# A change to a kernel

A Trainium2 kernel in raw Bass. Each change is traced through the code before it is run; then its result is given, and at the end why.

## The inputs

From the reference program:

~~~python
D_MODEL = 1024
BATCH = 1
SEQ = 2048
DEPTH = 1
D_MIX = D_MODEL
DN_WIDTH = D_MIX // 2
DN_HEADS = 4
DN_HEAD_DIM = DN_WIDTH // DN_HEADS
DN_CONV = 4
DN_CHUNK = 64
CF_WIDTH = D_MIX - DN_WIDTH
CF_KERNEL = 31
IN_COLS = 4 * DN_WIDTH + 2 * DN_HEADS + 2 * CF_WIDTH
N_GROUPS = 8
EXPERTS_PER_GROUP = 8
N_EXPERTS = N_GROUPS * EXPERTS_PER_GROUP
TOP_K = 2
D_EXPERT = D_MODEL // 2
MOE_BLOCK = 128
EPS = 1e-6
N_MOD = 6
kernel_name = "hybrid_deltanet_conformer_hmoe_block"
F32 = jnp.float32
_drawn_inputs = setup_inputs
def setup_inputs(seed: int = 0) -> dict:
    key = jax.random.key(seed)
    ks = jax.random.split(key, 32)
    L, D = DEPTH, D_MODEL
    nrm = lambda k, shape, s: jax.random.normal(k, shape, F32) * s
    gain = lambda k, shape: 1.0 + 0.02 * jax.random.normal(k, shape, F32)
    dt = jnp.exp(jax.random.uniform(ks[7], (L, DN_HEADS), F32) * (math.log(0.1) - math.log(1e-3)) + math.log(1e-3))
    return {
        "x": nrm(ks[0], (BATCH, SEQ, D), 1.0),
        "c": nrm(ks[1], (BATCH, D), 1.0),
        "w_ada": nrm(ks[2], (L, D, N_MOD * D), 0.5 * D ** -0.5),
        "b_ada": nrm(ks[3], (L, N_MOD * D), 0.02),
        "norm_pre_mix": gain(ks[4], (L, D)),
        "norm_post_mix": gain(ks[5], (L, D)),
        "w_in": nrm(ks[6], (L, D, IN_COLS), D ** -0.5),
        "dn_conv_w": nrm(ks[8], (L, DN_CONV, 3 * DN_WIDTH), DN_CONV ** -0.5),
        "dn_a_log": jnp.log(jax.random.uniform(ks[9], (L, DN_HEADS), F32, 1.0, 16.0)),
        "dn_dt_bias": dt + jnp.log(-jnp.expm1(-dt)),
        "dn_norm_w": gain(ks[10], (L, DN_HEAD_DIM)),
        "cf_pw1_b": nrm(ks[11], (L, 2 * CF_WIDTH), 0.02),
        "cf_dw_w": nrm(ks[12], (L, CF_KERNEL, CF_WIDTH), CF_KERNEL ** -0.5),
        "cf_dw_b": nrm(ks[13], (L, CF_WIDTH), 0.02),
        "cf_ln_w": gain(ks[14], (L, CF_WIDTH)),
        "cf_ln_b": nrm(ks[15], (L, CF_WIDTH), 0.02),
        "w_out": nrm(ks[16], (L, D_MIX, D), D_MIX ** -0.5),
        "norm_pre_ffn": gain(ks[17], (L, D)),
        "norm_post_ffn": gain(ks[18], (L, D)),
        "w_router_group": nrm(ks[19], (L, D, N_GROUPS), D ** -0.5),
        "b_router_group": nrm(ks[20], (L, N_GROUPS), 0.01),
        "w_router_expert": nrm(ks[21], (L, D, N_EXPERTS), D ** -0.5),
        "b_router_expert": nrm(ks[22], (L, N_EXPERTS), 0.01),
        "w_gate": nrm(ks[23], (L, N_EXPERTS, D, D_EXPERT), D ** -0.5),
        "w_up": nrm(ks[24], (L, N_EXPERTS, D, D_EXPERT), D ** -0.5),
        "w_down": nrm(ks[25], (L, N_EXPERTS, D_EXPERT, D), D_EXPERT ** -0.5),
    }
def setup_inputs(seed=0):
    import zlib
    import numpy as np
    out = dict(_drawn_inputs(seed))
    spreads = {}
    factors = {'cf_ln_b': 2.693, 'norm_post_ffn': 8.0, 'b_router_expert': 2.887}
    for name, (base, spread) in spreads.items():
        noise = np.random.default_rng([zlib.crc32(name.encode()), seed]).standard_normal(out[name].shape)
        drawn = base * np.exp(spread * noise) if base else spread * noise
        out[name] = __import__('jax').numpy.asarray(drawn.astype(out[name].dtype))
    for name, factor in factors.items():
        out[name] = (out[name] * factor).astype(out[name].dtype)
    return out
~~~

## The kernel

This version passes the check below. Parts that the changes do not touch are left out, as marked.

~~~python
from contextlib import ExitStack
import numpy as np
import concourse.bass as bass
from concourse import mybir
from concourse.alu_op_type import AluOpType as ALU
P = 128
SEQ, D = 2048, 1024
NCH = SEQ // P
KD = D // P
HEADS, HD = 4, 128
DNW = HEADS * HD
CFW = D - DNW
# ... lines 13 to 19 left out
NE = NG * EPG
# ... lines 21 to 26 left out
PAIRS = NE // 2
STEPS = 2 * SEQ // HB + PAIRS
# ... lines 29 to 52 left out
def build_setup(nc, ctx, t, dram):
    with ExitStack() as own:
        def sb(name, shape, dt=F32):
            return own.enter_context(nc.sbuf_tensor(name, shape, dt))
        def sem(name):
            return t.ctx.enter_context(nc.semaphore(name))
# ... lines 59 to 64 left out
        pa = [own.enter_context(nc.psum_tensor(f"ada_ps{s}", [P, 512], F32)) for s in range(2)]
        pt = [own.enter_context(nc.psum_tensor(f"modT_ps{s}", [P, KD, P], F32)) for s in range(2)]
        params_in, rows_in, w_in_loaded = sem("params_in"), sem("rows_in"), sem("w_in_loaded")
        wa_in = [sem("wa_in0"), sem("wa_in1")]
        c_silu, c_spread, ada_ps, ada_added = sem("c_silu"), sem("c_spread"), sem("ada_ps"), sem("ada_added")
        modT_ps, modT_read, tail, decay_exp = sem("modT_ps"), sem("modT_read"), sem("setup_tail"), sem("decay_exp")
        g2_out = sem("g2_out")
        NA = 6 * D // 512
        COLS = (0, 1, 3, 4)
        block = own.enter_context(nc.Block())
# ... lines 75 to 106 left out
        def _(pe):
# ... lines 108 to 116 left out
            for q, m in enumerate(COLS):
# ... lines 118 to 151 left out
def build_mixer(nc, t, dram):
    sems = []
    with ExitStack() as own:
        def sb(name, shape, dt=F32):
            return own.enter_context(nc.sbuf_tensor(name, shape, dt))
        def sem(name):
            sems.append(nc.alloc_semaphore(name))
            return sems[-1]
# ... lines 160 to 195 left out
        def ps(name, shape):
            return own.enter_context(nc.psum_tensor(name, shape, F32))
# ... lines 198 to 204 left out
        (x_loaded, x_ss, x_var, x_rstd, xn_ready, xnT_ps, hT_ready) = map(sem, (
            "x_loaded", "x_ss", "x_var", "x_rstd", "xn_ready", "xnT_ps", "hT_ready"))
        (cfa_ps, cfb_ps, q_ps, k_ps, v_ps, z_ps, ba_ps) = map(sem, (
            "cfa_ps", "cfb_ps", "q_ps", "k_ps", "v_ps", "z_ps", "ba_ps"))
        (cfa_evac, cfb_evac, q_evac, k_evac, v_evac, z_evac) = map(sem, (
            "cfa_evac", "cfb_evac", "q_evac", "k_evac", "v_evac", "z_evac"))
        halo_dn, halo_cf, glu_done, cf_tap, dn_tap, z_ready = map(sem, (
            "halo_dn", "halo_cf", "glu_done", "cf_tap", "dn_tap", "z_ready"))
        (ba_biased, ba_neg, ba_exp, ba_ln, beta_den, softplus, g_ready, gU_ready, dec_ps, gates_ps,
         dec_exp, gates_exp, EU_ready, nbe_ready) = map(sem, (
            "ba_biased", "ba_neg", "ba_exp", "ba_ln", "beta_den", "softplus", "g_ready", "gU_ready",
            "dec_ps", "gates_ps", "dec_exp", "gates_exp", "EU_ready", "nbe_ready"))
        (qkv_act, qk_sq, kv_ps, ssq_ps, ssn_ready, rqk_ready, khat_ready, bv_ready, kw_ready, kdec_ready,
         khatT_ps, khatT_ready, kk_ps, attn_ps, KT_ready, attnT_ready) = map(sem, (
# ... lines 219 to 221 left out
        mask_done, p1_ps, p_ready, tp_ps, t_ready, pn_ps, n_ready = map(sem, (
            "mask_done", "p1_ps", "p_ready", "tp_ps", "t_ready", "pn_ps", "n_ready"))
        (wT_ps, nwT_ready, oS_ps, vn_ps, vn_ready, oa_ps, dS_ps, S_decayed, S_ready, o_step, o_ss, o_rs,
         o_gated, oT_ps, oT_ready) = map(sem, (
            "wT_ps", "nwT_ready", "oS_ps", "vn_ps", "vn_ready", "oa_ps", "dS_ps", "S_decayed", "S_ready",
            "o_step", "o_ss", "o_rs", "o_gated", "oT_ps", "oT_ready"))
        (mean_ps, xc_ready, xc_sq, var_ps, lnr_var, lnr_ready, lnd_ready, lnr_ps, cfn_ready, cf_ready) = map(sem, (
            "mean_ps", "xc_ready", "xc_sq", "var_ps", "lnr_var", "lnr_ready", "lnd_ready", "lnr_ps", "cfn_ready",
            "cf_ready"))
        (xr_loaded, mix_ps, mix_ss, mix_var, mix_rstd, mix_normed, x1_ready, x1_ss, x1_var, x1_rstd,
         h2n_ready, x1_out, h2n_out, h2T_ps, h2T_ready, lg_ps, lg_ready, lg_out, pstep, consts_set) = map(sem, (
# ... lines 233 to 239 left out
        def chunk(ap, i):
            return ap[bass.ds(i, 1)].rearrange("o p d -> (o p) d")
        ITEMS = ((COL_CFA, 1, cfa_ps, v_evac, 0), (COL_CFB, 0, cfb_ps, z_evac, 0),
                 (0, 1, q_ps, cfa_evac, 1), (DNW, 0, k_ps, cfb_evac, 1), (2 * DNW, 1, v_ps, q_evac, 1))
        block = own.enter_context(nc.Block())
# ... lines 245 to 274 left out
        def _(pe):
# ... lines 276 to 282 left out
            def project(j, first, last):
                for g in range(first, last):
# ... lines 285 to 401 left out
            def project_out(i, first, last):
                if first:
# ... lines 404 to 407 left out
                for half in range(2):
                    for k in range(first, last):
                        mm = pe.matmul(wide[:, half * 512:(half + 1) * 512], mixT[:, k, :],
                                       t.wout[:, k, half * 512:(half + 1) * 512], start=(k == HEADS), stop=(k == HEADS - 1))
                if not first:
# ... lines 413 to 425 left out
            def turn(i, before, front, ahead):
# ... lines 427 to 438 left out
                if before:
# ... lines 440 to 443 left out
                for l in range(LEVELS):
# ... lines 445 to 452 left out
                    if before and l == 1:
# ... lines 454 to 478 left out
        def _(act):
# ... lines 480 to 568 left out
            def turn(i, before, front, ahead):
                j = i + 1
                if before:
# ... lines 572 to 577 left out
                if before:
# ... lines 579 to 622 left out
        def _(pool):
            def rsqrt_row(src, mid, dst, after, var, done, j):
# ... lines 625 to 627 left out
                pool.tensor_tensor(dst, mid, hp[:, 0:1], ALU.pow).then_inc(done, 1)
# ... lines 629 to 691 left out
            def turn(i, before, front, ahead):
                j = i + 1
                if before:
                    rsqrt_row(ss1, v1, rs1, mix_ss, mix_var, mix_rstd, i - 1)
                keys(i)
                if before:
# ... lines 698 to 725 left out
        def _(dve):
# ... lines 727 to 747 left out
            def cf_rounds(j, first, last):
                for r in range(first, last):
# ... lines 750 to 897 left out
            o2_ready, o_scaled = sem("o2_ready"), sem("o_scaled")
            def turn(i, before, front, ahead):
                j = i + 1
                keys(i)
                if front:
                    front_halo(j)
                if before:
                    post(i - 1)
                khats(i)
                ln_center(i)
                if before:
                    h2(i - 1)
                scores(i)
                ln_eps(i)
                for l in range(LEVELS):
                    r = 4 * (l - 1)
                    level_p(i, l)
                    if front and l > 0:
                        cf_rounds(j, r, r + 2)
                    level_t(i, l)
                    level_n(i, l)
                    if l == 0 and front:
                        front_glu(j)
                    if l == 1:
                        ln_scale(i)
                    if l == 2 and before:
                        logits(i - 1)
                    if front and 0 < l < LEVELS - 1:
                        cf_rounds(j, r + 2, r + 4)
                if ahead:
                    front_xn(i + 2)
                if front:
                    dn_conv(j, 0, q_evac)
                    dn_conv(j, 1, k_evac)
                output(i)
                if front:
                    dn_conv(j, 2, v_evac)
                gate(i)
                if front:
                    front_ba(j)
                    cf_rounds(j, 22, 26)
                    front_g(j)
                    cf_rounds(j, 26, CFT)
                    front_nbe(j)
            front_xn(0)
            front_halo(0)
            front_glu(0)
            cf_rounds(0, 0, CFT)
            dn_conv(0, 0, q_evac)
            dn_conv(0, 1, k_evac)
            dn_conv(0, 2, v_evac)
            front_xn(1)
            front_ba(0)
            front_g(0)
            front_nbe(0)
            turn(0, False, True, True)
            with dve.Fori(1, NCH - 2) as i:
                turn(i, True, True, True)
            turn(NCH - 2, True, True, False)
            turn(NCH - 1, True, False, False)
            post(NCH - 1)
            h2(NCH - 1)
# ... lines 960 to 970 stand in the diff
    with ExitStack() as own:
        def sb(name, shape, dt=F32):
            return own.enter_context(nc.sbuf_tensor(name, shape, dt))
        def sem(name):
            return t.ctx.enter_context(nc.semaphore(name))
        lg = sb("lg_all", [P, NCH, NR])
        ids0 = sb("ids0", [P, NCH, 2], I32)
        io8 = sb("io8", [P, 2, NG])
        iop = sb("iop", [P, 1])
        gm, gs, m1, m2, ix, ew, dk = (sb(n, [P, NCH]) for n in ("gm", "gs", "m1", "m2", "ix", "ew", "dk"))
        ge, eq, ohg, sel, oh1, oh2, sel2 = (sb(n, [P, NCH, NG]) for n in ("ge", "eq", "ohg", "sel", "oh1", "oh2", "sel2"))
        M1, M2, MM, CC, V = (sb(n, [P, NCH, NG, EPG]) for n in ("M1", "M2", "MM", "CC", "V"))
        tot, keyrow, cmp_, perm, base_of, diag, base = (
            sb(n, [P, NE]) for n in ("tot", "keyrow", "cmp", "perm", "base_of", "base_diag", "base"))
        rkc = sb("rank_consts", [P, 2 * NE + 1])
        keycol, rankcol, nbcol, basecol = (sb(n, [P, 1]) for n in ("keycol", "rankcol", "nbcol", "basecol"))
        nbi = sb("nbi", [P, 1], I32)
        starts = sb("starts", [P, PAIRS + 1])
        di, rowi, stepi = (sb(n, [P, NCH], I32) for n in ("di", "rowi", "stepi"))
        dest = sb("dest", [P, NCH, 2], U32)
        fill = sb("fill", [P, STEPS + 2], U32)
        rk = own.enter_context(nc.psum_tensor("rank_ps", [P, NCH * NE], F32))
        ip = own.enter_context(nc.psum_tensor("info_ps", [P, 512], F32))
        cb = own.enter_context(nc.psum_tensor("count_ps", [P, 512], F32))
        cn, ccol, nbr, basr = cb[:, 0:NE], cb[0:NE, NE:NE + 1], cb[:, 2 * NE:3 * NE], cb[:, 3 * NE:4 * NE]
        loaded, step, shifted, gexp, need_e2, e2, m_ready, rank_ps, perm_ready, order_ps, diag_ready, base_ps = map(
            sem, ("route_in", "route_step", "group_shifted", "group_exp", "gap_ready", "gap_exp", "choices_ready",
                  "rank_ps", "perm_ready", "order_ps", "diag_ready", "base_ps"))
        filled, dest_ready, scattered, table_in = map(sem, ("filled", "dest_ready", "scattered", "table_in"))
        fill_set, info_ready, ready = sem("fill_set"), sem("info_ready"), sem("route_ready")
        block = own.enter_context(nc.Block())
        @block.sync
        def _(sp):
            sp.dma_start(lg[:], dram["lg"].rearrange("t p e -> p t e")).then_inc(loaded, 16)
            sp.dma_start(ids0[:], dram["ids"]).then_inc(loaded, 16)
            sp.dma_start(io8[:], dram["io8"]).then_inc(loaded, 16)
            sp.dma_start(iop[:], dram["iop"]).then_inc(loaded, 16)
            sp.dma_start(rkc[:], dram["rkc"]).then_inc(loaded, 16)
            sp.wait_ge(fill_set, 1)
# ... lines 1010 to 1016 stand in the diff
        @block.gpsimd
        def _(pool):
            pool.memset(fill[:], FREE_ROW).then_inc(fill_set, 1)
            pool.wait_ge(filled, 16)
            pool.wait_ge(dest_ready, 2)
            for n in range(NCH):
                for k in range(2):
                    pool.indirect_dma_start(
                        out=dram["table"], out_offset=bass.IndirectOffsetOnAxis(ap=dest[:, n, k:k + 1], axis=0),
                        in_=ids0[:, n, k:k + 1].bitcast(U32), in_offset=None).then_inc(scattered, 16)
            pool.wait_ge(scattered, 16 * 2 * NCH)
        @block.scalar
        def _(act):
            act.wait_ge(shifted, 1)
            act.activation(ge[:], ge[:], ACT.Exp).then_inc(gexp, 1)
            act.wait_ge(need_e2, 1)
            act.activation(ew[:], ew[:], ACT.Exp).then_inc(e2, 1)
        @block.tensor
        def _(pe):
            pe.wait_ge(m_ready, 1)
            mmv = MM[:].rearrange("p t g e -> p (t g e)")
            ccv = CC[:].rearrange("p t g e -> p (t g e)")
            pe.matmul(cn, t.cst[:, C_ONE, :], tot[:], start=True, stop=True)
            pe.matmul(ccol, tot[:], t.cst[:, C_ONE, 0:1], start=True, stop=True).then_inc(rank_ps, 1)
            for half in range(2):
                c = slice(half * 512, half * 512 + 512)
                pe.matmul(rk[:, c], t.cst[:, C_US, :], mmv[:, c], start=True, stop=False)
                mm = pe.matmul(rk[:, c], t.cst[:, C_ONE, :], ccv[:, c], start=False, stop=True)
            mm.then_inc(rank_ps, 1)
            pe.wait_ge(perm_ready, 1)
            pe.matmul(nbr, nbcol[0:NE, :].to_broadcast([NE, P]), perm[0:NE, :], start=True, stop=True)
            pe.matmul(ip[0:1, 0:NE], iop[0:NE, :], perm[0:NE, :], start=True, stop=True).then_inc(order_ps, 1)
            pe.wait_ge(diag_ready, 1)
            pe.matmul(basr, t.cst[0:NE, C_ONE, :], diag[0:NE, :], start=True, stop=True).then_inc(base_ps, 1)
        @block.vector
        def _(dve):
            count = [0]
            def then(ins):
                count[0] += 1
                ins.then_inc(step, 1)
                dve.wait_ge(step, count[0])
            def onehot(values, top, out):
                then(dve.tensor_tensor(eq[:], values, over_cols(top, NG), ALU.is_equal))
                then(dve.scalar_tensor_tensor(eq[:], eq[:], -64.0, over_heads(io8[:, 1, :], NCH), ALU.mult, ALU.add))
                then(dve.tensor_reduce(ix[:], eq[:], AXX, ALU.min))
                then(dve.tensor_tensor(out, over_heads(io8[:, 0, :], NCH), over_cols(ix[:], NG), ALU.is_equal))
            dve.wait_ge(loaded, 80)
            G = lg[:, :, 0:NG]
            E = lg[:, :, NG:NR].rearrange("p t (g e) -> p t g e", g=NG)
            then(dve.tensor_reduce(gm[:], G, AXX, ALU.max))
            dve.tensor_tensor(ge[:], G, over_cols(gm[:], NG), ALU.subtract).then_inc(shifted, 1)
            onehot(G, gm[:], ohg[:])
            ohg4 = ohg[:].unsqueeze(3).to_broadcast([P, NCH, NG, EPG])
            then(dve.tensor_tensor(V[:], E, ohg4, ALU.mult))
            then(dve.tensor_reduce(sel[:], V[:].rearrange("p t g e -> p t e g"), AXX, ALU.add))
            then(dve.tensor_reduce(m1[:], sel[:], AXX, ALU.max))
            onehot(sel[:], m1[:], oh1[:])
            then(dve.scalar_tensor_tensor(sel2[:], oh1[:], -1e30, sel[:], ALU.mult, ALU.add))
            then(dve.tensor_reduce(m2[:], sel2[:], AXX, ALU.max))
# ... lines 1076 to 1090 left out
            then(dve.tensor_copy(nbcol[0:NE, :], nbi[0:NE, :]))
            then(dve.tensor_scalar(cmp_[0:NE, :], keyrow[0:NE, :], keycol[0:NE, :], None, ALU.is_gt))
            then(dve.tensor_reduce(rankcol[0:NE, :], cmp_[0:NE, :], AXX, ALU.add))
            then(dve.memset(starts[:, 0:1], 0.0))
            dve.tensor_scalar(perm[0:NE, :], rkc[0:NE, NE:2 * NE], rankcol[0:NE, :], None,
                              ALU.is_equal).then_inc(perm_ready, 1)
            dve.wait_ge(order_ps, 1)
            dve.wait_ge(perm_ready, 1)
            then(dve.tensor_tensor_scan(starts[:, 1:], t.cst[:, C_ONE, 0:PAIRS], nbr.rearrange("p (r s) -> p s r", s=2)[:, 0, :],
                                        0.0, ALU.mult, ALU.add))
            dve.tensor_copy(r.info[0:1, 0:NE], ip[0:1, 0:NE]).then_inc(info_ready, 1)
            dve.tensor_copy(r.info[0:1, NE:], starts[0:1, :]).then_inc(info_ready, 1)
            bo = base_of[0:NE, :].rearrange("p (r s) -> p r s", s=2)
            for side in range(2):
                then(dve.tensor_scalar(bo[:, :, side], starts[0:NE, 0:PAIRS], float(HB), float(side * SIDE), ALU.mult,
                                       ALU.add))
            then(dve.tensor_tensor(base_of[0:NE, :], base_of[0:NE, :], perm[0:NE, :], ALU.mult))
            then(dve.tensor_reduce(basecol[0:NE, :], base_of[0:NE, :], AXX, ALU.add))
            dve.tensor_scalar(diag[0:NE, :], t.cst[0:NE, C_ID, 0:NE], basecol[0:NE, :], None,
                              ALU.mult).then_inc(diag_ready, 1)
            dve.wait_ge(base_ps, 1)
            then(dve.tensor_copy(base[:], basr))
            dve.wait_ge(rank_ps, 2)
            v3 = V[:].rearrange("p t g e -> p t (g e)")
            then(dve.tensor_tensor(v3, rk[:].rearrange("p (t e) -> p t e", t=NCH), over_heads(base[:], NCH), ALU.add))
            for k, M in enumerate((M1, M2)):
                then(dve.tensor_tensor(M[:], M[:], V[:], ALU.mult))
                then(dve.tensor_reduce(dk[:], M[:].rearrange("p t g e -> p t (g e)"), AXX, ALU.add))
                then(dve.tensor_copy(di[:], dk[:]))
                then(dve.tensor_scalar(rowi[:], di[:], HB - 1, None, ALU.bitwise_and))
                then(dve.tensor_scalar(stepi[:], di[:], SIDE - 1, None, ALU.bitwise_and))
                then(dve.tensor_scalar(stepi[:], stepi[:], 6, None, ALU.logical_shift_right))
                then(dve.tensor_scalar(di[:], di[:], 13, None, ALU.logical_shift_right))
                then(dve.scalar_tensor_tensor(rowi[:], di[:], float(HB), rowi[:], ALU.mult, ALU.add))
                dve.scalar_tensor_tensor(dest[:, :, k], rowi[:], float(STEPS + 2), stepi[:], ALU.mult,
                                         ALU.add).then_inc(dest_ready, 1)
                dve.wait_ge(dest_ready, k + 1)
            dve.wait_ge(gexp, 1)
            then(dve.tensor_reduce(gs[:], ge[:], AXX, ALU.add))
            dve.wait_ge(e2, 1)
            then(dve.scalar_tensor_tensor(gs[:], ew[:], 1.0, gs[:], ALU.add, ALU.mult))
            then(dve.reciprocal(r.wts[:, :, 0], gs[:]))
            then(dve.tensor_tensor(r.wts[:, :, 1], r.wts[:, :, 0], ew[:], ALU.mult))
            dve.wait_ge(info_ready, 2)
            dve.wait_ge(table_in, 16)
            dve.tensor_scalar(r.tok[:].bitcast(I32), r.ids[:].bitcast(I32), 1, None,
                              ALU.logical_shift_right).then_inc(ready, 1)
            dve.wait_ge(ready, 1)
def build_experts(nc, r, t, dram):
    with ExitStack() as own:
        def sb(name, shape, dt=F32):
            return own.enter_context(nc.sbuf_tensor(name, shape, dt))
        def sem(name):
            return t.ctx.enter_context(nc.semaphore(name))
        wdn = sb("wdn", [P, SLOTS, KE, D])
        xg, xT = sb("xg", [P, D]), sb("xT", [P, KD, P])
        hs, hT = sb("hid", [P, DE]), sb("hidT", [P, KE, P])
        y = sb("y", [P, D])
        gcol, scol = sb("gather_rows", [P, 1], U32), sb("scatter_rows", [P, 1], U32)
        gate, up = (own.enter_context(nc.psum_tensor(n, [P, DE], F32)) for n in ("gate_ps", "up_ps"))
# ... lines 1151 to 1157 stand in the diff
            "up_done", "silu_done", "hid_ready", "hidT_done", "hidT_ready", "y0_done", "y1_done", "y0_ready",
            "y1_ready"))
        y_done, y_ready = (y0_done, y1_done), (y0_ready, y1_ready)
        ident = t.cst[:, C_ID, :]
        sides = (slice(0, HB), slice(HB, P))
        def start_of(eng, pair):
            return eng.value_load(r.info[0:1, bass.ds(pair + NE, 1)], min_val=0, max_val=STEPS)
        def steps_of(eng):
            return eng.value_load(r.info[0:1, NE + PAIRS:NE + PAIRS + 1], min_val=2 * SEQ // P, max_val=STEPS)
        block = own.enter_context(nc.Block())
        @block.sync
        def _(sp):
# ... lines 1170 to 1200 stand in the diff
            def gather(s):
                pool.wait_ge(x_in, 16 * s)
                pool.wait_ge(xT_ps, 2 * s)
                pool.tensor_copy(gcol[:], r.tok[:, bass.ds(s, 1)]).then_inc(gcol_set, 1)
                pool.wait_ge(gcol_set, s + 1)
                pool.wait_ge(cleared, 1)
                pool.indirect_dma_start(out=xg[:], out_offset=None, in_=dram["h2"],
                                        in_offset=bass.IndirectOffsetOnAxis(ap=gcol[:], axis=0),
                                        bounds_check=s + (SEQ - 1), oob_is_err=False).then_inc(x_in, 16)
            def scatter(s):
                pool.wait_ge(y_out, 16 * s)
                pool.tensor_copy(scol[:], r.ids[:, bass.ds(s, 1)]).then_inc(scol_set, 1)
                pool.wait_ge(scol_set, s + 1)
                pool.wait_ge(y0_ready, s + 1)
                pool.wait_ge(y1_ready, s + 1)
                pool.wait_ge(cleared, 1)
                pool.indirect_dma_start(out=dram["y"], out_offset=bass.IndirectOffsetOnAxis(ap=scol[:], axis=0),
                                        in_=y[:], in_offset=None,
                                        bounds_check=s + (2 * SEQ - 1), oob_is_err=False).then_inc(y_out, 16)
            pool.memset(xg[:], 0.0).then_inc(cleared, 1)
            pool.wait_ge(cleared, 1)
            gather(0)
            with pool.Fori(0, steps) as s:
                gather(s + 1)
                scatter(s)
            pool.wait_ge(x_in, 16 * (steps + 1))
            pool.wait_ge(y_out, 16 * steps)
        @block.tensor
        def _(pe):
            def x_transposes(s, half):
                if half == 0:
                    pe.wait_ge(x_in, 16 * (s + 1))
                    pe.wait_ge(xT_ready, s)
                xv = xg[:].rearrange("p (q k) -> p k q", k=KD)
                for k in range(4 * half, 4 * half + 4):
                    mm = pe.transpose(xp[half][:, k % 4, :], xv[:, k, :], ident)
                mm.then_inc(xT_ps, 1)
            def gate_up(s, u, m):
                out, before, done = ((gate, silu_done, gate_done), (up, hid_ready, up_done))[m]
                if m == 0:
                    pe.wait_ge(xT_ready, s + 1)
                pe.wait_ge(before, s)
                for k in range(KD):
                    for side in range(2):
                        mm = pe.matmul(out[sides[side], :], xT[:, k, sides[side]], r.wgu[:, 2 * u + side, m * KD + k, :],
                                       start=(k == 0), stop=(k == KD - 1))
                mm.then_inc(done, 1)
            def hid_transposes(s):
                pe.wait_ge(hid_ready, s + 1)
                pe.wait_ge(hidT_ready, s)
                hv = hs[:].rearrange("p (q k) -> p k q", k=KE)
                for k in range(KE):
                    mm = pe.transpose(hp[:, k, :], hv[:, k, :], ident)
                mm.then_inc(hidT_done, 1)
            def down(s, u, half):
                pe.wait_ge(hidT_ready, s + 1)
                pe.wait_ge(y_ready[half], s)
                for k in range(KE):
                    for side in range(2):
                        mm = pe.matmul(yp[half][sides[side], :], hT[:, k, sides[side]],
                                       wdn[:, 2 * u + side, k, half * 512:(half + 1) * 512],
                                       start=(k == 0), stop=(k == KE - 1))
                mm.then_inc(y_done[half], 1)
            x_transposes(0, 0)
            x_transposes(0, 1)
            with pe.Fori(0, PAIRS // 2) as i:
# ... lines 1267 to 1280 stand in the diff
        def _(act):
            steps = steps_of(act)
            def x_evac(s):
                act.wait_ge(xT_ps, 2 * (s + 1))
                act.wait_ge(up_done, s)
                for k in range(KD):
                    ins = act.activation(xT[:, k, :], xp[k // 4][:, k % 4, :], ACT.Identity,
                                         bias=t.B2[:, k:k + 1], scale=t.A2[:, k:k + 1])
                ins.then_inc(xT_ready, 1)
            def silu(s):
                act.wait_ge(gate_done, s + 1)
                act.wait_ge(hidT_done, s)
                act.activation(hs[:], gate[:], ACT.Silu).then_inc(silu_done, 1)
            def hid_evac(s):
                act.wait_ge(hidT_done, s + 1)
                act.wait_ge(y1_done, s)
                act.copy(hT[:], hp[:]).then_inc(hidT_ready, 1)
            x_evac(0)
            with act.Fori(0, steps) as s:
                silu(s)
                hid_evac(s)
                x_evac(s + 1)
        @block.vector
        def _(dve):
            steps = steps_of(dve)
            with dve.Fori(0, steps) as s:
                dve.wait_ge(up_done, s + 1)
                dve.wait_ge(silu_done, s + 1)
                dve.tensor_tensor(hs[:], hs[:], up[:], ALU.mult).then_inc(hid_ready, 1)
                for half in range(2):
                    dve.wait_ge(y_done[half], s + 1)
                    dve.wait_ge(y_out, 16 * s)
                    dve.tensor_copy(y[:, half * 512:(half + 1) * 512], yp[half][:]).then_inc(y_ready[half], 1)
def build_combine(nc, r, t, dram):
    with ExitStack() as own:
        def sb(name, shape, dt=F32):
            return own.enter_context(nc.sbuf_tensor(name, shape, dt))
        def sem(name):
            return t.ctx.enter_context(nc.semaphore(name))
        def two(make, name, *a):
            return [make(f"{name}{u}", *a) for u in range(2)]
        G2 = sb("G2", [P, D])
        yy, xx, oo = two(sb, "yy", [P, 2, D]), two(sb, "xx", [P, D]), two(sb, "oo", [P, D])
        junk = two(sb, "junk2_", [P, D], BF16)
        ss, var, rs = two(sb, "css", [P, 1]), two(sb, "cvar", [P, 1]), two(sb, "crs", [P, 1])
        hp = sb("half_pow2", [P, 2])
        g2_in, hp_set = sem("g2_in"), sem("half_pow_set")
        y_in, x_in, first, moe, ss_done, var_done, rs_done, scaled, added, stored = (two(sem, n) for n in (
            "cy_in", "cx_in", "first_weighted", "moe_ready", "c_ss", "c_var", "c_rstd", "c_scaled", "c_added", "c_stored"))
        yd = dram["y"].rearrange("(n p k) d -> n p k d", p=P, k=2)
        x1d = dram["x1"].rearrange("(n p) d -> n p d", p=P)
        od = dram["out"].rearrange("o (n p) d -> (o n) p d", p=P)
        TURNS = NCH // 2
        block = own.enter_context(nc.Block())
        @block.sync
        def _(sp):
            sp.dma_start(G2[:], dram["g2"].to_broadcast([P, D])).then_inc(g2_in, 16)
            with sp.Fori(0, TURNS) as i:
                for u in range(2):
                    sp.wait_ge(moe[u], i)
                    sp.dma_start(yy[u][:], yd[bass.ds(2 * i + u, 1)].rearrange("o p k d -> (o p) k d")).then_inc(y_in[u], 16)
                    sp.wait_ge(added[u], i)
                    sp.dma_start(xx[u][:], x1d[bass.ds(2 * i + u, 1)].rearrange("o p d -> (o p) d")).then_inc(x_in[u], 16)
        @block.scalar
        def _(act):
            with act.Fori(0, TURNS) as i:
                for u in range(2):
                    act.wait_ge(moe[u], i + 1)
                    act.activation(junk[u][:], oo[u][:], ACT.Square, accum_out=ss[u][:]).then_inc(ss_done[u], 1)
                for u in range(2):
                    act.wait_ge(added[u], i + 1)
                    act.dma_start(od[bass.ds(2 * i + u, 1)].rearrange("o p d -> (o p) d"), oo[u][:]).then_inc(stored[u], 16)
            for u in range(2):
                act.wait_ge(stored[u], 16 * TURNS)
        @block.gpsimd
        def _(pool):
            pool.memset(hp[:, 0:1], -0.5)
            pool.memset(hp[:, 1:2], D * EPS).then_inc(hp_set, 1)
            pool.wait_ge(hp_set, 1)
            with pool.Fori(0, TURNS) as i:
                for u in range(2):
                    pool.wait_ge(ss_done[u], i + 1)
                    pool.tensor_tensor(var[u][:], ss[u][:], hp[:, 1:2], ALU.add).then_inc(var_done[u], 1)
                    pool.wait_ge(var_done[u], i + 1)
                    pool.tensor_tensor(rs[u][:], var[u][:], hp[:, 0:1], ALU.pow).then_inc(rs_done[u], 1)
        @block.vector
        def _(dve):
            dve.wait_ge(g2_in, 16)
            with dve.Fori(0, TURNS) as i:
                for u in range(2):
                    w = r.wts[:, bass.ds(2 * i + u, 1), :].rearrange("p o k -> p (o k)")
                    dve.wait_ge(y_in[u], 16 * (i + 1))
                    dve.wait_ge(stored[u], 16 * i)
                    dve.tensor_scalar(oo[u][:], yy[u][:, 0, :], w[:, 0:1], None, ALU.mult).then_inc(first[u], 1)
                    dve.wait_ge(first[u], i + 1)
                    dve.scalar_tensor_tensor(oo[u][:], yy[u][:, 1, :], w[:, 1:2], oo[u][:], ALU.mult,
                                             ALU.add).then_inc(moe[u], 1)
                for u in range(2):
                    dve.wait_ge(rs_done[u], i + 1)
                    dve.scalar_tensor_tensor(oo[u][:], oo[u][:], rs[u][:], G2[:], ALU.mult, ALU.mult).then_inc(scaled[u], 1)
                    dve.wait_ge(scaled[u], i + 1)
                    dve.wait_ge(x_in[u], 16 * (i + 1))
                    dve.tensor_tensor(oo[u][:], oo[u][:], xx[u][:], ALU.add).then_inc(added[u], 1)
class Tiles:
    pass
def build(nc, dram):
    with ExitStack() as ctx:
        def sb(where, name, shape, dt=F32):
            return where.enter_context(nc.sbuf_tensor(name, shape, dt))
        t, r = Tiles(), Tiles()
        t.ctx = ctx
        t.cst = sb(ctx, "cst", [P, C_MATS, P])
        t.A2, t.B2 = sb(ctx, "A2", [P, KD]), sb(ctx, "B2", [P, KD])
        with ExitStack() as mix:
            t.A1, t.B1 = sb(mix, "A1", [P, KD]), sb(mix, "B1", [P, KD])
            t.chp = sb(mix, "chp", [P, CH_COLS])
            t.G1 = sb(mix, "G1", [P, D])
            t.dnn = sb(mix, "dnn", [P, HD])
            t.gaterow, t.babias = sb(mix, "gaterow", [P, 2 * HEADS]), sb(mix, "babias", [P, 2 * HEADS])
            t.nega, t.halfb = sb(mix, "nega", [P, HEADS]), sb(mix, "halfb", [P, 2 * CFG])
            t.rbias = sb(mix, "rbias", [P, NR])
            t.wr = sb(mix, "wr", [P, KD, NR])
            t.win, t.wout = sb(mix, "win", [P, KD, IN_COLS]), sb(mix, "wout", [P, KD, D])
            build_setup(nc, mix, t, dram)
            build_mixer(nc, t, dram)
        r.ids, r.tok = sb(ctx, "ids", [P, STEPS + 2], U32), sb(ctx, "tok", [P, STEPS + 2], U32)
# ... lines 1407 to 1413 stand in the diff
def _constants():
    p, c = np.arange(P)[:, None], np.arange(P)[None, :]
    mats = [p == c, c >= p, c > p, c < p, np.ones((P, P))]
    mats += [(((p ^ c) >> n) == 1) & (c > p) for n in range(LEVELS)]
    cst = np.stack(mats, axis=1).astype(np.float32)
    pair = np.stack([np.arange(PAIRS // 2), PAIRS - 1 - np.arange(PAIRS // 2)], axis=1).reshape(-1)
    rank_at = (2 * pair[:, None] + np.arange(2)[None, :]).reshape(-1)
    rkc = np.concatenate([np.broadcast_to(NE - 1 - np.arange(NE), (P, NE)), np.broadcast_to(rank_at, (P, NE)),
                          NE - 1 - np.arange(P)[:, None]], axis=1).astype(np.float32)
    io8 = np.broadcast_to(np.stack([np.arange(8), np.arange(8) + 64]), (P, 2, 8)).astype(np.float32)
    iop = np.arange(P, dtype=np.float32)[:, None]
    tok = np.arange(NCH)[None, :] * P + np.arange(P)[:, None]
    ids = np.stack([2 * tok, 2 * tok + 1], axis=2).astype(np.int32)
    return {"cst": cst, "io8": io8, "iop": iop, "ids": ids, "rkc": rkc}
def kernel(**inputs):
    import concourse.bacc as _bacc
    from concourse.bass_utils import run_bass_kernel_spmd as _run
    a = {n: np.asarray(v) for n, v in inputs.items()}
    def cols(v):
        return np.swapaxes(v.reshape((-1, P) + v.shape[1:]), 0, 1)
    def flat(v):
        return np.ascontiguousarray(v).reshape(P, -1)
    chp = np.concatenate([
        flat(cols(a["c"][0])), flat(cols(a["norm_pre_mix"][0])), flat(a["norm_pre_ffn"][0].reshape(P, KD)),
        flat(cols(a["dn_conv_w"][0].T)), flat(cols(a["cf_pw1_b"][0])), flat(cols(a["cf_dw_w"][0].T)),
        flat(cols(a["cf_dw_b"][0])), flat(cols(a["cf_ln_w"][0])), flat(cols(a["cf_ln_b"][0]))], axis=1)
    rows = np.concatenate([a[n][0].reshape(-1) for n in (
        "b_ada", "norm_post_mix", "norm_post_ffn", "dn_norm_w", "dn_a_log", "dn_dt_bias",
        "b_router_group", "b_router_expert")])[None, :]
    w_r = np.concatenate([a["w_router_group"][0], a["w_router_expert"][0]], axis=1).reshape(P, KD, NR)
    feeds = {"x": a["x"][0], "chp": chp, "rows": rows, "w_ada": a["w_ada"][0], "w_in": cols(a["w_in"][0]),
             "w_out": cols(a["w_out"][0]), "w_r": w_r, "w_gate": a["w_gate"][0], "w_up": a["w_up"][0],
             "w_down": a["w_down"][0]}
    feeds.update(_constants())
    nc = _bacc.Bacc("TRN2", target_bir_lowering=False, num_devices=1, dynamic_dma_scratch_size=2048)
    arrays, dram = {}, {}
    for n, v in feeds.items():
        v = np.ascontiguousarray(v)
        arrays[f"in_{n}_dram"] = v
        dram[n] = nc.dram_tensor(f"in_{n}_dram", v.shape, mybir.dt.from_np(v.dtype), kind="ExternalInput").ap()
    for n, shape, dt in (("x1", (SEQ, D), F32), ("h2", (SEQ, D), F32), ("y", (2 * SEQ, D), F32),
                         ("lg", (NCH, P, NR), F32), ("g2", (1, D), F32), ("table", (P * (STEPS + 2), 1), U32)):
        dram[n] = nc.dram_tensor(f"{n}_dram", shape, dt, kind=SCRATCH).ap()
    dram["out"] = nc.dram_tensor("out_0_dram", (1, SEQ, D), F32, kind="ExternalOutput").ap()
    build(nc, dram)
    got = _run(nc, [arrays], core_ids=[0])
    return got.results[0]["out_0_dram"]
~~~

## The check

Each version is built for the chip and then run in the instruction-level simulator with its race detector on. The run must end, and the outputs must be finite and agree with the reference within bounds. A version can fail by a data race, a semaphore race, a deadlock, NaN or inf, wrong values, a read of memory that it has not written, or a refusal by the build. The simulator fills memory that was never written with NaN and refuses most reads of bytes that still belong to an earlier tile.

## Change 1, to the kernel above

~~~diff
--- before.py
+++ after.py
@@ -960,11 +960,14 @@
             logits(NCH - 1)
     nc.clear_and_free_semaphores(sems)
     nc.all_engine_barrier()
-def load_gate_up(sp, r, dram, experts, u):
-    for m, (w, landed) in enumerate((("w_gate", r.gate_in), ("w_up", r.up_in))):
+def load_gate_up(sp, r, dram, experts, u, landed):
+    for m, (w, done) in enumerate((("w_gate", r.gate_in), ("w_up", r.up_in))):
         for side in range(2):
+            if m:
+                sp.wait_ge(r.gate_in[u][side], landed)
             sp.dma_start(r.wgu[:, 2 * u + side, m * KD:(m + 1) * KD, :].rearrange("p k f -> p (k f)"),
-                         dram[w][bass.ds(experts[side], 1)].rearrange("o (p k) f -> p (o k f)", p=P)).then_inc(landed[u], 16)
+                         dram[w][bass.ds(experts[side], 1)].rearrange("o (p k) f -> p (o k f)", p=P)).then_inc(
+                             done[u][side], 16)
 def experts_of(sp, r, i, u):
     return [sp.value_load(r.info[0:1, bass.ds(4 * i + 2 * u + side, 1)], min_val=0, max_val=NE - 1) for side in range(2)]
 def build_routing(nc, r, t, dram):
@@ -1010,7 +1013,7 @@
             sp.dma_start(dram["table"].rearrange("(p b) o -> p (b o)", p=P), fill[:]).then_inc(filled, 16)
             sp.wait_ge(info_ready, 2)
             for u in range(2):
-                load_gate_up(sp, r, dram, experts_of(sp, r, 0, u), u)
+                load_gate_up(sp, r, dram, experts_of(sp, r, 0, u), u, 16)
             sp.wait_ge(scattered, 16 * 2 * NCH)
             sp.dma_start(r.ids[:], dram["table"].rearrange("(p b) o -> p (b o)", p=P)).then_inc(table_in, 16)
             sp.wait_ge(table_in, 16)
@@ -1151,7 +1154,6 @@
         xp = [own.enter_context(nc.psum_tensor(f"xT{n}_ps", [P, 4, P], F32)) for n in range(2)]
         hp = own.enter_context(nc.psum_tensor("hidT_ps", [P, KE, P], F32))
         yp = [own.enter_context(nc.psum_tensor(f"y{n}_ps", [P, 512], F32)) for n in range(2)]
-        dn_in = [sem(f"down_in{u}") for u in range(2)]
         (cleared, gcol_set, scol_set, x_in, y_out, xT_ps, xT_ready, gate_done, up_done, silu_done, hid_ready,
          hidT_done, hidT_ready, y0_done, y1_done, y0_ready, y1_ready) = map(sem, (
             "xg_cleared", "gather_rows_set", "scatter_rows_set", "x_in", "y_out", "xT_done", "xT_ready", "gate_done",
@@ -1170,31 +1172,34 @@
             def load(i, u):
                 experts = experts_of(sp, r, i, u)
                 first = isinstance(i, int)
+                landed = 16
                 if not first:
                     end = start_of(sp, 2 * i + u - 1)
-                    sp.reg_mul(pair_landed, i, 32)
-                    landed = sp.snap(pair_landed)
+                    sp.reg_mul(counts[0], i, 16)
+                    sp.reg_add(counts[1], counts[0], 16)
+                    before, landed = (sp.snap(x) for x in counts)
+                    for side in range(2):
+                        sp.wait_ge(r.dn_in[1 - u][side], landed if u else before)
+                        sp.wait_ge(r.gate_in[u][side], before)
+                        sp.wait_ge(r.up_in[u][side], before)
                     sp.wait_ge(up_done, end)
-                    sp.wait_ge(r.gate_in[u], landed)
-                    sp.wait_ge(r.up_in[u], landed)
-                    load_gate_up(sp, r, dram, experts, u)
-                if not first:
+                    load_gate_up(sp, r, dram, experts, u, landed)
                     sp.wait_ge(y1_done, end)
-                    sp.wait_ge(dn_in[u], landed)
                 for side in range(2):
+                    sp.wait_ge(r.up_in[u][side], landed)
                     sp.dma_start(wdn[:, 2 * u + side].rearrange("p k d -> p (k d)"),
                                  dram["w_down"][bass.ds(experts[side], 1)].rearrange(
-                                     "o (p k) d -> p (o k d)", p=P)).then_inc(dn_in[u], 16)
-            pair_landed = sp.alloc_register("pair_landed")
+                                     "o (p k) d -> p (o k d)", p=P)).then_inc(r.dn_in[u][side], 16)
+            counts = [sp.alloc_register(n) for n in ("landed_before", "landed")]
             load(0, 0)
             load(0, 1)
             with sp.Fori(1, PAIRS // 2) as i:
                 load(i, 0)
                 load(i, 1)
             for u in range(2):
-                sp.wait_ge(r.gate_in[u], 32 * (PAIRS // 2))
-                sp.wait_ge(r.up_in[u], 32 * (PAIRS // 2))
-                sp.wait_ge(dn_in[u], 32 * (PAIRS // 2))
+                for side in range(2):
+                    for weights_in in (r.gate_in, r.up_in, r.dn_in):
+                        sp.wait_ge(weights_in[u][side], 16 * (PAIRS // 2))
         @block.gpsimd
         def _(pool):
             steps = steps_of(pool)
@@ -1267,14 +1272,17 @@
                 for u in range(2):
                     first, end = start_of(pe, 2 * i + u), start_of(pe, 2 * i + u + 1)
                     with pe.Fori(first, end) as s:
-                        pe.wait_ge(r.gate_in[u], 32 * (i + 1))
+                        pe.wait_ge(r.gate_in[u][0], 16 * (i + 1))
+                        pe.wait_ge(r.gate_in[u][1], 16 * (i + 1))
                         gate_up(s, u, 0)
-                        pe.wait_ge(r.up_in[u], 32 * (i + 1))
+                        pe.wait_ge(r.up_in[u][0], 16 * (i + 1))
+                        pe.wait_ge(r.up_in[u][1], 16 * (i + 1))
                         gate_up(s, u, 1)
                         x_transposes(s + 1, 0)
                         hid_transposes(s)
                         x_transposes(s + 1, 1)
-                        pe.wait_ge(dn_in[u], 32 * (i + 1))
+                        pe.wait_ge(r.dn_in[u][0], 16 * (i + 1))
+                        pe.wait_ge(r.dn_in[u][1], 16 * (i + 1))
                         down(s, u, 0)
                         down(s, u, 1)
         @block.scalar
@@ -1407,7 +1415,9 @@
         r.info = sb(ctx, "info", [1, NE + PAIRS + 1], I32)
         r.wts = sb(ctx, "wts", [P, NCH, 2])
         r.wgu = sb(ctx, "wgu", [P, SLOTS, 2 * KD, DE])
-        r.gate_in, r.up_in = ([ctx.enter_context(nc.semaphore(f"{n}{u}")) for u in range(2)] for n in ("gate_in", "up_in"))
+        r.gate_in, r.up_in, r.dn_in = (
+            [[ctx.enter_context(nc.semaphore(f"{n}{u}{side}")) for side in range(2)] for u in range(2)]
+            for n in ("gate_in", "up_in", "down_in"))
         build_routing(nc, r, t, dram)
         build_experts(nc, r, t, dram)
         build_combine(nc, r, t, dram)
~~~

### Trace

1. Hunks in order.
- `load_gate_up` gains `landed`. The gate and up loads of each side now increment `done[u][side]`, and each up load first waits on `r.gate_in[u][side]`.
- `build_routing` passes 16.
- `build_experts` drops its local `dn_in`.
- `load` on SP computes `before` and `landed` from two registers, waits on `r.dn_in[1 - u]`, `r.gate_in[u]` and `r.up_in[u]` per side, then loads. Each down load waits on `r.up_in[u][side]`. The final waits become 16 * 16 per semaphore.
- The PE waits are split by side.
- `build` creates 12 semaphores in place of 6.
- No buffer, bank or shape changes.

2. Names. The nested comprehension gives `gate_in00` to `gate_in11`, and likewise for `up_in` and `down_in`, so all are distinct. They are entered on `ctx` before `build_routing`, so `r.dn_in` exists at every use. The printed code uses the bare `dn_in` in the down-load wait, its increment, the final waits and the PE wait, and the diff rewrites all four. In `load_gate_up` the loop variable `done` holds the list and `landed` is the parameter, so neither is shadowed. `counts` is assigned after `def load` but before `load(0, 0)`. Is there room for six more semaphores? The mixer's are released by `clear_and_free_semaphores`. Those left are the setup's visible ones, twenty in routing (twelve, four, three and `route_step` among them), 17 in experts, 22 in combine and these 12, which is far under the 256 that the Trainium skill's overview gives.

3. Registers. `sp.reg_mul(counts[0], i, 16)` and `sp.reg_add(counts[1], counts[0], 16)` give 16i and 16i + 16. Both are then taken by `snap`, as a register's value must be. Could the second `load` in one trip rewrite a register under a live value? It runs after every wait of the first, and it writes the same two numbers for the same `i`, so even an aliased value would be right. Live SP values per load are two experts, `end`, `before` and `landed`. The register limit is not printed, but the growth is one register and one value per load.

4. Routing. SP calls `load_gate_up(..., 0, 16)`: gate side 0, gate side 1, wait `gate_in00` >= 16, up side 0, wait `gate_in01` >= 16, up side 1. Slot 1 follows in the same way. Each wait is on a DMA already issued from the same queue, and that DMA depends on nothing further. `table_in` comes later, and DVE waits for it, but SP never waits for that DVE step. The scatters on gpsimd need `filled` and `dest_ready`. `filled` is incremented by a DMA issued before these waits, and DVE needs nothing further from SP for `dest_ready`. No cycle arises; SP only stalls longer.

5. Counts at the first trips. `load(0, u)` uses `landed = 16`: it waits `up_in[u][side]` >= 16, then issues the down load. `load(1, 0)` has before 16 and landed 32. It waits `dn_in[1]` >= 16 (issued by `load(0, 1)`), `gate_in[0]` >= 16 and `up_in[0]` >= 16. After `up_done` it issues the gates, waits `gate_in[0][side]` >= 32, and issues the ups. After `y1_done` it waits `up_in[0][side]` >= 32 and issues the downs. `load(1, 1)` waits `dn_in[0]` >= 32, exactly what has just been issued. At i = 8 the numbers are 128 and 144, and at i = 15 they are 240 and 256. The final waits ask 16 * 16 = 256 of each, which equals sixteen loads of 16 apiece. Every target is reachable.

6. The removed wait. The old code had `sp.wait_ge(dn_in[u], landed)` before rewriting `wdn`; the new code waits on `dn_in[1 - u]` at the top instead. Can a down load overwrite `wdn[:, 2*u+side]` while its predecessor is in flight?
- For u = 1 at trip i, `load(i, 0)` waited `dn_in[1]` >= 16i, which covers the load of trip i - 1.
- For u = 0 at i >= 2, `load(i - 1, 1)` waited `dn_in[0]` >= 16i.
- For u = 0 at i = 1, `load(0, 1)` has no such wait because `first` is true.

7. That last gap rests on the PE. SP waits `y1_done` >= `end`, where `end` is the start of pair 1. If pair 0 has at least one step, PE executed `pe.wait_ge(r.dn_in[0][0], 16)` and its side 1 twin before `down`, and `mm.then_inc(y_done[half], 1)` follows, so SP's wait orders both DMAs transitively. With zero steps this order through PE would be lost. Does pair 0 have steps? `rankcol` counts the keys greater than each expert's key, and `rank_at` starts with 0, 1, so position 0 holds the largest key. The formation of the keys is in the omitted lines. The name `tot` and the descending rank suggest token count, and pair 0 then holds the busiest expert of 4096 choices. The chain therefore holds, granted that keying.

8. Gate and up overwrites. `wgu` for slot u at trip i is last read by pair 2i + u - 2, whose end is `start_of(2*i + u - 1)`. `up_done` >= `end` covers every gate and up matmul, since PE issues `gate_up(s, u, 0)` before `gate_up(s, u, 1)` and matmuls complete in order. The waits on `gate_in[u][side]` and `up_in[u][side]` >= `before` order write after write. `wdn` is guarded by `y1_done` >= `end` in the same way.

9. Semaphore races. The Trainium skill's DMA page warns that two DMAs in flight on one semaphore can meet a wait with mixed increments. Each semaphore now has one DMA per trip.
- gate and up: SP itself waits for the prior count before the next issue.
- down: steps 6 and 7 show the same.

Could PE still be facing a wait for 16(i + 1) when the next trip's increments begin? The next gate and up loads need `up_done` of that pair's last step, after PE's gate and up waits. The next down load needs `y1_done`, after the down wait. Both rest on the pair having at least one step. Within a step PE waits for both sides before each use, so no matmul reads an unlanded side.

10. Deadlock. `load(i, 0)` waits for pair 2i - 2 to finish, whose weights came from `load(i - 1, 0)`; `load(i, 1)` waits for pair 2i - 1, whose weights came from `load(i - 1, 1)`. Both were wholly issued before. PE's `x_transposes(s + 1, ...)` depends on gpsimd and ACT, not on SP. The waits on weight semaphores all look back to issued DMAs, so the progress argument stays whole.

11. Weighing. The change tightens ordering nearly everywhere. The riskiest access is the second write of `wdn` for slot 0 at i = 1, closed by `sp.wait_ge(y1_done, end)` through PE's `dn_in` waits, given that pair 0 is not empty. Residual doubt lies in the unseen key computation and in `reg_add` being accepted. The forecast is a pass.

Verdict before the run: it passes the check (chance of passing: 89 in 100).

### Result

The version passed the check.

## Why change 1 passed

A near version failed with a semaphore race:

~~~text
SemaphoreRace: SP (I-4501) waits for semaphore $114 gate_in0 >= 16, which can be met by SP (I-4494) (incremented it to 16) and also by SP (I-4499) (incremented it to 32): on hardware the wait may pass after either.
~~~

From that version to this one (the hunks that bear on the fault; 3 others are left out):

~~~diff
--- before.py
+++ after.py
@@ -961,11 +961,12 @@
     nc.clear_and_free_semaphores(sems)
     nc.all_engine_barrier()
-def load_gate_up(sp, r, dram, experts, u, half, whole):
-    for m, (w, landed) in enumerate((("w_gate", r.gate_in), ("w_up", r.up_in))):
+def load_gate_up(sp, r, dram, experts, u, landed):
+    for m, (w, done) in enumerate((("w_gate", r.gate_in), ("w_up", r.up_in))):
         for side in range(2):
             if m:
-                sp.wait_ge(r.gate_in[u], whole if side else half)
+                sp.wait_ge(r.gate_in[u][side], landed)
             sp.dma_start(r.wgu[:, 2 * u + side, m * KD:(m + 1) * KD, :].rearrange("p k f -> p (k f)"),
-                         dram[w][bass.ds(experts[side], 1)].rearrange("o (p k) f -> p (o k f)", p=P)).then_inc(landed[u], 16)
+                         dram[w][bass.ds(experts[side], 1)].rearrange("o (p k) f -> p (o k f)", p=P)).then_inc(
+                             done[u][side], 16)
 def experts_of(sp, r, i, u):
     return [sp.value_load(r.info[0:1, bass.ds(4 * i + 2 * u + side, 1)], min_val=0, max_val=NE - 1) for side in range(2)]
@@ -1013,5 +1014,5 @@
             sp.wait_ge(info_ready, 2)
             for u in range(2):
-                load_gate_up(sp, r, dram, experts_of(sp, r, 0, u), u, 16, 32)
+                load_gate_up(sp, r, dram, experts_of(sp, r, 0, u), u, 16)
             sp.wait_ge(scattered, 16 * 2 * NCH)
             sp.dma_start(r.ids[:], dram["table"].rearrange("(p b) o -> p (b o)", p=P)).then_inc(table_in, 16)
@@ -1173,24 +1173,23 @@
                 experts = experts_of(sp, r, i, u)
                 first = isinstance(i, int)
-                half, whole = 16, 32
+                landed = 16
                 if not first:
                     end = start_of(sp, 2 * i + u - 1)
-                    sp.reg_mul(pair_landed[0], i, 32)
-                    sp.reg_add(pair_landed[1], pair_landed[0], 16)
-                    sp.reg_add(pair_landed[2], pair_landed[0], 32)
-                    landed, half, whole = (sp.snap(x) for x in pair_landed)
-                    sp.wait_ge(dn_in[1 - u], whole if u else landed)
+                    sp.reg_mul(counts[0], i, 16)
+                    sp.reg_add(counts[1], counts[0], 16)
+                    before, landed = (sp.snap(x) for x in counts)
+                    for side in range(2):
+                        sp.wait_ge(r.dn_in[1 - u][side], landed if u else before)
+                        sp.wait_ge(r.gate_in[u][side], before)
+                        sp.wait_ge(r.up_in[u][side], before)
                     sp.wait_ge(up_done, end)
-                    sp.wait_ge(r.gate_in[u], landed)
-                    sp.wait_ge(r.up_in[u], landed)
-                    load_gate_up(sp, r, dram, experts, u, half, whole)
+                    load_gate_up(sp, r, dram, experts, u, landed)
                     sp.wait_ge(y1_done, end)
-                    sp.wait_ge(dn_in[u], landed)
                 for side in range(2):
-                    sp.wait_ge(r.up_in[u], whole if side else half)
+                    sp.wait_ge(r.up_in[u][side], landed)
                     sp.dma_start(wdn[:, 2 * u + side].rearrange("p k d -> p (k d)"),
                                  dram["w_down"][bass.ds(experts[side], 1)].rearrange(
-                                     "o (p k) d -> p (o k d)", p=P)).then_inc(dn_in[u], 16)
-            pair_landed = [sp.alloc_register(f"pair_landed{n}") for n in range(3)]
+                                     "o (p k) d -> p (o k d)", p=P)).then_inc(r.dn_in[u][side], 16)
+            counts = [sp.alloc_register(n) for n in ("landed_before", "landed")]
             load(0, 0)
             load(0, 1)
@@ -1414,5 +1416,7 @@
         r.wts = sb(ctx, "wts", [P, NCH, 2])
         r.wgu = sb(ctx, "wgu", [P, SLOTS, 2 * KD, DE])
-        r.gate_in, r.up_in = ([ctx.enter_context(nc.semaphore(f"{n}{u}")) for u in range(2)] for n in ("gate_in", "up_in"))
+        r.gate_in, r.up_in, r.dn_in = (
+            [[ctx.enter_context(nc.semaphore(f"{n}{u}{side}")) for side in range(2)] for u in range(2)]
+            for n in ("gate_in", "up_in", "down_in"))
         build_routing(nc, r, t, dram)
         build_experts(nc, r, t, dram)
~~~

The change makes SP wait for one weight load while the other side's load is still in flight. The easiest place to break is the first wait in `load_gate_up`: both gate loads are issued before the side 0 up load waits.

The near version let both gate loads increment `gate_in[u]` and waited for `half`, 16. The message names SP (I-4501) waiting for `gate_in0` >= 16, which I-4494 (to 16) and I-4499 (to 32) can both meet. These are likely the side 0 and side 1 gate loads of the first call, with `16, 32` from `build_routing`. The increments of two loads in flight on one semaphore can mix, so 16 does not say that side 0 has landed.

Here the increment goes to `done[u][side]` and the wait is `sp.wait_ge(r.gate_in[u][side], landed)`, so one load alone can bring the semaphore to `landed`. The down loads wait on `r.up_in[u][side]` likewise.

Across trips, SP's waits keep each semaphore to one load in flight. For `r.dn_in[0]` at i = 1 the order runs through PE's waits and `sp.wait_ge(y1_done, end)`.

The rule comes from the message. The Trainium skill's DMA page agrees: up to 16 engines add their increments separately, and two DMAs sharing a semaphore can mix them.

On a chip. No chip run of this version is shown, and a pass in the simulator leaves that open.

The trace in hindsight. The forecast was right. Step 9 decided it: one DMA per semaphore per trip, with the earlier count awaited before the next issue.

Steps 2 and 10 contain false words. Step 2, "twenty in routing": the printed names give 12 + 4 + 3 = 19, `route_step` being one of the twelve. Step 10, "all look back to issued DMAs": true of SP's waits only; PE can reach its wait for 16(i + 1) before SP has issued that load, and SP's earlier-pair waits keep it free of a cycle.

Step 7 rested on left-out key lines and a guess that pair 0 has steps. The pass agrees with that for this input and does not prove it for others. The pass settles the doubts about `reg_add` and the registers.

To carry over. When a change adds a wait for one of several DMAs in flight, check that each increment to the same semaphore that the wait does not count is ordered after the wait or after the increments that the wait counts.
